# A change to a kernel

A Trainium2 kernel in raw Bass. Each change is traced through the code before it is run; then its result is given, and at the end why.

## The inputs

From the reference program:

~~~python
D_MODEL = 1024
BATCH = 1
SEQ = 256
DEPTH = 2
N_A_LAYERS = DEPTH // 2
N_B_LAYERS = DEPTH - N_A_LAYERS
N_DENSE = (DEPTH + 1) // 2
N_MOE = DEPTH // 2
D_RNN = D_MODEL
N_LRU_BLOCKS = 8
LRU_BW = D_RNN // N_LRU_BLOCKS
CONV_W = 4
LRU_C = 8.0
N_HEADS = 16
HEAD_DIM = 64
D_ATTN = N_HEADS * HEAD_DIM
Q_BLOCK = 128
D_FF = 2816
N_EXPERTS = 8
TOP_K = 2
D_EXP = 3584
EPS = 1e-6
kernel_name = "yoco_rglru_fox_moe_hybrid"
_drawn_inputs = setup_inputs
def setup_inputs(seed: int = 0) -> dict:
    key = jax.random.key(seed)
    ks = jax.random.split(key, 24)
    f32 = jnp.float32
    def nrm(k, shape, fan_in):
        return jax.random.normal(k, shape, f32) * (fan_in ** -0.5)
    x = jax.random.normal(ks[0], (BATCH, SEQ, D_MODEL), f32)
    norm_g = 1.0 + 0.02 * jax.random.normal(ks[1], (DEPTH, 2, D_MODEL), f32)
    lru_w_in = nrm(ks[2], (N_A_LAYERS, D_MODEL, 2 * D_RNN), D_MODEL)
    lru_conv_w = nrm(ks[3], (N_A_LAYERS, CONV_W, D_RNN), CONV_W)
    lru_conv_b = 0.02 * jax.random.normal(ks[4], (N_A_LAYERS, D_RNN), f32)
    lru_gate_w = nrm(ks[5], (N_A_LAYERS, 2, N_LRU_BLOCKS, LRU_BW, LRU_BW), LRU_BW)
    lru_gate_b = 0.1 * jax.random.normal(ks[6], (N_A_LAYERS, 2, D_RNN), f32)
    u = jax.random.uniform(ks[7], (N_A_LAYERS, D_RNN), f32, minval=0.9, maxval=0.999)
    s = u ** (1.0 / LRU_C)
    lru_lambda = jnp.log(s) - jnp.log1p(-s)
    lru_w_out = nrm(ks[8], (N_A_LAYERS, D_RNN, D_MODEL), D_RNN)
    kv_norm_g = 1.0 + 0.02 * jax.random.normal(ks[9], (D_MODEL,), f32)
    w_kvf = nrm(ks[10], (D_MODEL, 2 * D_ATTN + N_HEADS), D_MODEL)
    b_f = 3.0 + 0.5 * jax.random.normal(ks[11], (N_HEADS,), f32)
    fox_w_qg = nrm(ks[12], (N_B_LAYERS, D_MODEL, 2 * D_ATTN), D_MODEL)
    fox_w_o = nrm(ks[13], (N_B_LAYERS, D_ATTN, D_MODEL), D_ATTN)
    mlp_w_gu = nrm(ks[14], (N_DENSE, D_MODEL, 2 * D_FF), D_MODEL)
    mlp_w_down = nrm(ks[15], (N_DENSE, D_FF, D_MODEL), D_FF)
    moe_router = nrm(ks[16], (N_MOE, D_MODEL, N_EXPERTS), D_MODEL)
    moe_w_gu = nrm(ks[17], (N_MOE, N_EXPERTS, D_MODEL, 2 * D_EXP), D_MODEL)
    moe_w_down = nrm(ks[18], (N_MOE, N_EXPERTS, D_EXP, D_MODEL), D_EXP)
    final_norm_g = 1.0 + 0.02 * jax.random.normal(ks[19], (D_MODEL,), f32)
    return {"x": x, "norm_g": norm_g, "lru_w_in": lru_w_in, "lru_conv_w": lru_conv_w,
            "lru_conv_b": lru_conv_b, "lru_gate_w": lru_gate_w, "lru_gate_b": lru_gate_b,
            "lru_lambda": lru_lambda, "lru_w_out": lru_w_out, "kv_norm_g": kv_norm_g,
            "w_kvf": w_kvf, "b_f": b_f, "fox_w_qg": fox_w_qg, "fox_w_o": fox_w_o,
            "mlp_w_gu": mlp_w_gu, "mlp_w_down": mlp_w_down, "moe_router": moe_router,
            "moe_w_gu": moe_w_gu, "moe_w_down": moe_w_down, "final_norm_g": final_norm_g}
def setup_inputs(seed=0):
    import zlib
    import numpy as np
    out = dict(_drawn_inputs(seed))
    spreads = {}
    factors = {'kv_norm_g': 3.728, 'final_norm_g': 2.83}
    for name, (base, spread) in spreads.items():
        noise = np.random.default_rng([zlib.crc32(name.encode()), seed]).standard_normal(out[name].shape)
        drawn = base * np.exp(spread * noise) if base else spread * noise
        out[name] = __import__('jax').numpy.asarray(drawn.astype(out[name].dtype))
    for name, factor in factors.items():
        out[name] = (out[name] * factor).astype(out[name].dtype)
    return out
~~~

## The kernel

This version passes the check below. Parts that the changes do not touch are left out, as marked.

~~~python
from contextlib import ExitStack
import concourse.bass as bass
from concourse import mybir
P = 128
D = 1024
T = 256
NT = T // P
KD = D // P
NHEADS = 16
HD = D // NHEADS
D_FF = 2816
D_EXP = 3584
NE = 8
# ... lines 14 to 21 left out
HALF = D // 2
# ... lines 23 to 33 left out
CAP = 96
NG = CAP // 32
ROUNDS = 3
# ... lines 37 to 42 left out
WIDTH = 3 * (N0 + N1)
SHORT = 64
BY_COUNT = (0, 1, 4, 5, 3, 6, 7, 2)
PAD = 16
R_NORM, R_KVN, R_CB, R_CW, R_GB, R_LAM, R_END = 0, 32, 40, 48, 80, 96, 104
def yoco_kernel(nc, x_in, norm_g, lru_w_in, lru_conv_w, lru_conv_b, lru_gate_w, lru_gate_b, lru_lambda,
# ... lines 49 to 51 left out
    ALU, ACT, AX = mybir.AluOpType, mybir.ActivationFunctionType, mybir.AxisListType
    ctx = ExitStack()
    with ctx:
        def sb(name, shape, dt=f32, into=ctx):
            return into.enter_context(nc.sbuf_tensor(name, shape, dt))
        def sem(name):
            return ctx.enter_context(nc.semaphore(name))
        sb("pad_to_256_bytes", [P, 32])
        with ExitStack() as dense:
# ... lines 61 to 64 left out
            alt_parts = sb("alt_parts", [P, KD * 2 * T], f32r, dense)
        ring = sb("ring", [P, RING])
        hT = sb("hT", [P, WIDTH])
        y_sb = sb("y_sb", [P, D])
        sel_f = sb("sel_f", [P, NT, P])
        sb("pad_alt", [P, 384 - NT * P])
# ... lines 71 to 76 stand in the diff
        upto = sb("upto", [P, P])
        before = sb("before", [P, P])
        mask2 = sb("mask2", [P, 2 * P])
        iota = sb("iota", [P, P])
        rows = sb("rows", [P, P])
# ... lines 82 to 109 left out
        slot_n = sb("slot_n", [P, 1])
# ... lines 111 to 113 left out
        place = sb("place", [P, 2, 2, T])
# ... lines 115 to 134 left out
        with ExitStack() as att:
            k_T = sb("k_T", [P, KD, T], f32, att)
            q_T = sb("q_T", [P, KD, T], f32, att)
            v_sb = sb("v_sb", [P, NT, D], f32, att)
            f_s = sb("f_s", [NHEADS, 8, T], f32, att)
            c_neg = sb("c_neg", [P, T], f32r, att)
# ... lines 141 to 143 left out
        with ExitStack() as side:
# ... lines 145 to 149 left out
        with ExitStack() as ffn:
            hid_hi = sb("hid_hi", [P, 2, 512], f32r, ffn)
            hid_lo = sb("hid_lo", [P, 2, 512], f32r, ffn)
            silu = sb("silu", [P, WIDE], f32, ffn)
            hid = sb("hid", [P, WIDE], f32, ffn)
        with ExitStack() as moe:
            silu_e = sb("silu_e", [P, WIDTH], f32, moe)
# ... lines 157 to 169 stand in the diff
            sb("to_w_T", [P, WIDTH + NT * CAP - NT * D], f32, entry)
            sel = sb("sel", [P, NT + 1, CAP], f32, entry)
        with ExitStack() as last:
            y_hi = sb("y_hi", [P, D], f32r, last)
            y_lo = sb("y_lo", [P, D], f32r, last)
            sb("hid_e_and_sel_n", [P, 2 * WIDTH - 2 * D + NT * CAP], f32, last)
# ... lines 176 to 180 left out
        tok_ps = banks2[3][:, 0:NG * T]
# ... lines 182 to 186 left out
        bank = [banks2[i // 2][:, (i % 2) * 512:(i % 2 + 1) * 512] for i in range(8)]
        raw_full = [sem(f"raw_full{i}") for i in range(RAW)]
        hi_done, lo_done, unit_used = sem("hi_done"), sem("lo_done"), sem("unit_used")
        x0_loaded, x1_loaded, rows_loaded, bf_loaded, gatew_loaded = (sem(n) for n in ("x0_loaded", "x1_loaded", "rows_loaded", "bf_loaded", "gatew_loaded"))
        first_hi, first_lo, rstd0_ready, msq0_ready = sem("first_hi"), sem("first_lo"), sem("rstd0_ready"), sem("msq0_ready")
        smallw_loaded, gfin_loaded, stored = (sem(n) for n in ("smallw_loaded", "gfin_loaded", "stored"))
        blank, consts = sem("blank"), sem("consts")
        rows_T, cols_ready = sem("rows_T"), sem("cols_ready")
        small_hi, small_lo = sem("small_hi"), sem("small_lo")
        lam_abs, lam_exp = sem("lam_abs"), sem("lam_exp")
        sq_act, rstd_ready, xs_ready = (sem(n) for n in ("sq_act", "rstd_ready", "xs_ready"))
        ms_ready, rms_ready, xs_act_ready, w_part, d_part, hT_done = (sem(n) for n in ("ms_ready", "rms_ready", "xs_act_ready", "w_part", "d_part", "hT_done"))
        norm_T, act_hi_done, act_lo_done = sem("norm_T"), sem("act_hi_done"), sem("act_lo_done")
        link_v = sem("link_v")
        tap_ready, xc_ready, gates_done, half_ready = (sem(n) for n in ("tap_ready", "xc_ready", "gates_done", "half_ready"))
        sig_done, loga_ready, decay_done, bx_done, sqrt_done, gelu_done = (sem(n) for n in ("sig_done", "loga_ready", "decay_done", "bx_done", "sqrt_done", "gelu_done"))
        yl_ready, alt_hi_done, alt_lo_done, x_added = (sem(n) for n in ("yl_ready", "alt_hi_done", "alt_lo_done", "x_added"))
        silu_done, h_done, hid_hi_done, hid_lo_done = (sem(n) for n in ("silu_done", "h_done", "hid_hi_done", "hid_lo_done"))
        gate_copied, gate_added, up_half, up_copied, up_added, low_copied = (sem(n) for n in ("gate_copied", "gate_added", "up_half", "up_copied", "up_added", "low_copied"))
        f_done, f_abs, f_exp, c_blank, c_ready, c_hi_done, c_lo_done, c_sel_ready = (sem(n) for n in ("f_done", "f_abs", "f_exp", "c_blank", "c_ready", "c_hi_done", "c_lo_done", "c_sel_ready"))
        k_ready, v_ready, q_ready, tg_ready = (sem(n) for n in ("k_ready", "v_ready", "q_ready", "tg_ready"))
        s_done, s_ready, p_exp, p_norm, pt_done, pt_ready, pv_done, o_ready, g_done = (sem(n) for n in ("s_done", "s_ready", "p_exp", "p_norm", "pt_done", "pt_ready", "pv_done", "o_ready", "g_done"))
        logits_done, o_part, v1_ready, e_ready, mask_ready, rank_done, njobs_ready = (sem(n) for n in ("logits_done", "o_part", "v1_ready", "e_ready", "mask_ready", "rank_done", "njobs_ready"))
        src_ready, ranks_read, counts_read = sem("src_ready"), sem("ranks_read"), sem("counts_read")
# ... lines 211 to 217 stand in the diff
        down_0_full = [sem(f"down_0_full{i}") for i in range(2)]
        part_done = sem("part_done")
        x_final, out_ready, y_half, sq4_act, sq4_dve, ms4_ready = (sem(n) for n in ("x_final", "out_ready", "y_half", "sq4_act", "sq4_dve", "ms4_ready"))
        def cols256(w, c):
            return w.rearrange("(k p) n -> p k n", p=P)[:, :, bass.ds(c * 256, 256)]
        def square(w, col_half, k_half):
            return w.rearrange("(k p) n -> p k n", p=P)[:, 4 * k_half:4 * k_half + 4, HALF * col_half:HALF * col_half + HALF]
# ... lines 225 to 255 left out
        def down_fill(j, u, last=False):
# ... lines 257 to 263 left out
        def _(sp):
# ... lines 265 to 303 left out
            def step(j, e, e_next):
                for k in range(KD):
                    sp.wait_ge(unit_used, used_in(j, k - 7))
                    gate(j + 1, e_next, k)
                of_ring = 6 if isinstance(j, int) and j == 0 else 7
                for u in range(of_ring):
                    sp.wait_ge(unit_used, used_in(j, u + 2))
                    down(j, e, u)
                for k in range(KD):
                    sp.wait_ge(unit_used, used_in(j, 9 + min(k, of_ring - 1)))
                    up(j + 1, e_next, k)
            def keep_half(rr):
                into = (down_0[:], xs[:].rearrange("p t d -> p (t d)"))[rr]
                sp.dma_start(into, e_dn[0][:, 6, 2 * D * rr:2 * D * rr + 2 * D]).then_inc(down_0_full[rr], 16)
# ... lines 318 to 361 left out
        def _(pool):
# ... lines 363 to 382 left out
            g.iota(slot_n[:], [[1, 1]], base=0, channel_multiplier=1,
                   allow_small_or_imprecise_dtypes=True).then_inc(slots_ready, 1)
            for t, ready in enumerate((rstd0_ready, rstd_ready)):
                pool.wait_ge(sq_act, t + 1)
                g.tensor_scalar(msq[:, 0, t:t + 1], ss[:, 0, t:t + 1], 1.0 / D, EPS, ALU.mult, ALU.add).then_inc(msq0_ready, 1)
# ... lines 388 to 390 left out
            pool.dma_start(wf_raw[:], w_kvf.rearrange("(k p) n -> p k n", p=P)[:, :, 2 * D:]).then_inc(smallw_loaded, 16)
# ... lines 392 to 437 left out
        def _(act):
            a = nc.scalar
            def split_hi(u, n=0):
# ... lines 441 to 443 left out
                a.activation(split_of(u)[0][:, :], raw[:, u % RAW, :], ACT.Copy).then_inc(hi_done, 1)
            def squares(t):
                a.activation(xs[:, t, :], x[:, t, :], ACT.Square, accum_out=ss[:, 0, t:t + 1]).then_inc(sq_act, 1)
            def norm_hi(gain, hi):
                for c in range(KD):
                    if c % 2 == 0:
                        act.wait_ge(norm_T, c // 2 + 1)
                    a.activation(hi[:, c, :], bank[c // 2][:, (c % 2) * T:(c % 2 + 1) * T], ACT.Copy,
                                 scale=cols[:, gain + c:gain + c + 1]).then_inc(act_hi_done, 1)
            def block_hi(n, t, gain, hi):
                for c in range(KD):
# ... lines 455 to 457 left out
                    a.activation(hi[:, c, t * P:(t + 1) * P], bank[4 + c // 2][:, lo:lo + P], ACT.Copy,
                                 scale=cols[:, gain + c:gain + c + 1]).then_inc(act_hi_done, 1)
# ... lines 460 to 474 left out
            a.activation(by_chunk_half(w_hi[:, 0, :], 0), by_chunk_half(raw[:, 0, :], 0), ACT.Copy).then_inc(first_hi, 1)
            act.wait_ge(cols_ready, 1)
            norm_hi(R_NORM, act_hi)
            a.activation(by_chunk_half(w_hi[:, 0, :], 1), by_chunk_half(raw[:, 0, :], 1), ACT.Copy).then_inc(hi_done, 1)
            split_hi(1)
            act.wait_ge(lam_abs, 1)
            a.activation(lam_s[:, 1, :], lam_s[:, 0, :], ACT.Exp, scale=-1.0).then_inc(lam_exp, 1)
# ... lines 482 to 488 left out
            def gate_tanhs(j):
                act.wait_ge(half_ready, 1)
                for c in (2 * j, 2 * j + 1):
# ... lines 492 to 494 left out
                    a.activation(th[:, c, :], bank[c % 4][:, 0:T], ACT.Tanh, scale=0.5, bias=half_gb[:, c:c + 1]).then_inc(sig_done, 1)
                    a.activation(i_sb[:, j % 2, c % 2, :], bank[c % 4][:, T:2 * T], ACT.Tanh, scale=0.5,
                                 bias=half_gb[:, KD + c:KD + c + 1]).then_inc(sig_done, 1)
            def decays(h):
                part = slice(4 * h, 4 * h + 4)
                act.wait_ge(loga_ready, h + 1)
                a.activation(decay[:, part, :], th[:, part, :], ACT.Exp, scale=-2.0).then_inc(decay_done, 1)
                act.wait_ge(decay_done, 2 * h + 1)
                a.activation(th[:, part, :], th[:, part, :], ACT.Tanh).then_inc(decay_done, 1)
            def half_sqrt(h):
                part = slice(4 * h, 4 * h + 4)
                act.wait_ge(decay_done, 2 * h + 2)
                a.activation(th[:, part, :], th[:, part, :], ACT.Sqrt, scale=0.25).then_inc(sqrt_done, 1)
# ... lines 508 to 511 left out
            def gated_hi(c):
                act.wait_ge(yl_ready, c + 1)
                a.activation(alt_hi[:, 2 * c:2 * c + 2, :], gelu[:, 2 * c:2 * c + 2, :], ACT.Copy).then_inc(alt_hi_done, 1)
# ... lines 515 to 544 left out
            a.activation(wf_hi[:], wf_raw[:], ACT.Copy).then_inc(small_hi, 1)
# ... lines 546 to 553 left out
            def gate_copy(u_gate, n):
                act.wait_ge(unit_used, units(u_gate, n) + 1)
                a.activation(gate_sum, gate_parts[:, :, 1, :], ACT.Copy).then_inc(gate_copied, 1)
# ... lines 557 to 560 left out
            def ff_hid(u_up, n, p, m):
                for f in range(2):
# ... lines 563 to 566 left out
                    a.activation(up_sum[:, f, :], up_parts[:, f, 1, :], ACT.Copy).then_inc(up_copied, 1)
                    act.wait_ge(h_done, 2 * p + f)
                    a.activation(hid_hi[:, m % 2, f * T:(f + 1) * T], hid[:, f * T:(f + 1) * T], ACT.Copy).then_inc(hid_hi_done, 1)
# ... lines 570 to 573 left out
            a.activation(hid_hi[:, 0, :].rearrange("p (k n) -> p k n", k=2), first_hid_T, ACT.Copy).then_inc(hid_hi_done, 1)
# ... lines 575 to 599 left out
            for k in range(1, 13):
                if k == 2:
                    act.wait_ge(act_lo_done, 5 * KD)
                    for c in range(KD):
                        a.activation(act_hi[:, c, :], bank[4 + c // 2][:, (c % 2) * T:(c % 2 + 1) * T], ACT.Copy,
                                     scale=cols[:, R_NORM + 2 * KD + c:R_NORM + 2 * KD + c + 1]).then_inc(act_hi_done, 1)
                if k == 12:
                    exps(0)
                if k == 5:
                    act.wait_ge(f_abs, 1)
                    a.activation(f_s[:, 2, :], f_s[:, 1, :], ACT.Exp, scale=-1.0).then_inc(f_exp, 1)
                if k == 9:
                    act.wait_ge(c_ready, 1)
                    act.wait_ge(c_blank, 1)
                    for row in (0, 64):
                        a.activation(c_neg[row:row + NHEADS, :], f_s[:, 0, :], ACT.Copy, scale=-1.0).then_inc(c_hi_done, 1)
                if k in (2, 4):
                    half = (k - 2) // 2
                    act.wait_ge(unit_used, U_V + k)
                    for t in range(NT):
                        a.activation(v_sb[:, t, HALF * half:HALF * half + HALF], bank[2 * half + t][:], ACT.Copy).then_inc(v_ready, 1)
                if 5 <= k <= 8:
                    act.wait_ge(unit_used, U_V + k)
                    a.activation(k_T[:, 2 * (k - 5):2 * (k - 5) + 2, :], unit_parts[(k - 5) % 2][:, :, 1, :],
                                 ACT.Copy).then_inc(low_copied, 1)
                if 9 <= k <= 11:
                    act.wait_ge(unit_used, U_V + k)
                    a.activation(q_T[:, 2 * (k - 9):2 * (k - 9) + 2, :], unit_parts[(k - 9) % 2][:, :, 1, :],
                                 ACT.Copy, scale=HD ** -0.5).then_inc(low_copied, 1)
                if k == 12:
                    act.wait_ge(unit_used, U_V + k)
                    a.activation(q_T[:, 6:8, :], bank[7][:].rearrange("p (c n) -> p c n", c=2), ACT.Copy, scale=HD ** -0.5).then_inc(q_ready, 1)
                if k < 12:
                    split_hi(U_V + k + LEAD)
            def probs_T(i):
# ... lines 635 to 637 left out
                a.activation(prob_T[:], banks2[1][:].rearrange("p (e n) -> p e n", e=2)[:, :, 0:3 * P], ACT.Copy).then_inc(pt_ready, 1)
            def out_gate(i):
# ... lines 640 to 643 left out
                a.activation(tg[:, i, :], bank[6 + i % 2][:, 0:T], ACT.Tanh, scale=0.5).then_inc(tg_ready, 1)
            def heads_hi(i):
                act.wait_ge(o_ready, i + 1)
                a.activation(alt_hi[:, i, :], q_T[:, i, :], ACT.Copy, scale=0.5).then_inc(alt_hi_done, 1)
# ... lines 648 to 663 left out
            def copy_xT(t, half):
                act.wait_ge(xT_done, 2 * t + half + 1)
                a.activation(x_T[:, 4 * half:4 * half + 4, t * P:(t + 1) * P], bank[6 + t][:].rearrange("p (c n) -> p c n", c=4),
                             ACT.Copy).then_inc(xT_copied, 1)
            def source(t):
                act.wait_ge(rstd3_ready, t + 1)
                a.activation(x_rs[:, t, :], x[:, t, :], ACT.Copy, scale=rstd3[:, t:t + 1]).then_inc(src_ready, 1)
# ... lines 671 to 676 left out
            for c in (0, 1, 4, 5):
                act.wait_ge(gathered, c // 2 + 1)
                a.activation(tokT[:, :, c, :], bank[4 + c // 2][:, (c % 2) * CAP:(c % 2 + 1) * CAP].rearrange("p (g m) -> p g m", g=NG), ACT.Copy,
                             scale=cols[:, R_NORM + 3 * KD + c:R_NORM + 3 * KD + c + 1]).then_inc(tok_act, 1)
            def expert_silu(j, short=False):
                act.wait_ge(part_done, 4 * j + 1)
                a.activation(silu_e[:, AB0:AB1], ab0_ps, ACT.Silu).then_inc(e_silu, 1)
                if short:
# ... lines 685 to 687 left out
                a.activation(silu_e[:, AB1:C0].rearrange("p (b n) -> p b n", b=2), ab1_ps, ACT.Silu).then_inc(e_silu, 2 if short else 1)
                if not short:
                    act.wait_ge(unit_used, gate_used(j))
                    a.activation(silu_e[:, C0:WIDTH], c_ps, ACT.Silu).then_inc(e_silu, 1)
            def copy_y(j, short=False):
                act.wait_ge(unit_used, used_in(j, 15))
                for half in range(2):
                    last = a.activation(y_sb[0:64, HALF * half:HALF * half + HALF], y_ab_ps[64 * half:64 * half + 64, :], ACT.Copy)
# ... lines 696 to 701 stand in the diff
                act.wait_ge(v1_ready, 1)
                for t in range(NT):
                    a.activation(route[:, 5, t, :], route[:, 0, t, :], ACT.Exp, bias=rcol[:, 0, t:t + 1]).then_inc(e_ready, 1)
            exponentials()
            a.activation(scrap[:], ident[:, 0:1], ACT.Silu)
            expert_silu(0)
            act.wait_ge(njobs_ready, 1)
# ... lines 709 to 727 stand in the diff
            for n, (t, half) in enumerate(((0, 0), (1, 0), (0, 1))):
                w = slice(HALF * half, HALF * half + HALF)
                act.wait_ge(x_final, n + 1)
                a.activation(xs[:, t, w], x[:, t, w], ACT.Square, scale=1.0 / 32, accum_out=ms4[:, half, t:t + 1]).then_inc(sq4_act, 1)
        @block.vector
        def _(dve):
# ... lines 734 to 739 left out
            def split_lo(u, n=0):
                dve.wait_ge(hi_done, units(u, n) + 1)
                v.tensor_tensor(split_of(u)[1][:, :], raw[:, u % RAW, :], split_of(u)[0][:, :].bitcast(f32),
                                ALU.subtract).then_inc(lo_done, 1)
            def norm_lo(before, gain, hi, lo, first_bank=0, chunks=range(KD)):
                for c in chunks:
                    if c % 2 == 0:
                        dve.wait_ge(act_hi_done, before + c + 2)
                    v.scalar_tensor_tensor(out=lo[:, c, :], in0=bank[first_bank + c // 2][:, (c % 2) * T:(c % 2 + 1) * T],
                                           scalar=cols[:, gain + c:gain + c + 1], in1=hi[:, c, :].bitcast(f32),
                                           op0=ALU.mult, op1=ALU.subtract).then_inc(act_lo_done, 1)
            def block_lo(n, t, gain, hi, lo, chunks=range(KD)):
                for c in chunks:
# ... lines 753 to 755 left out
                    v.scalar_tensor_tensor(out=lo[:, c, t * P:(t + 1) * P], in0=bank[4 + c // 2][:, at:at + P],
                                           scalar=cols[:, gain + c:gain + c + 1], in1=hi[:, c, t * P:(t + 1) * P].bitcast(f32),
                                           op0=ALU.mult, op1=ALU.subtract).then_inc(act_lo_done, 1)
# ... lines 759 to 776 left out
            def block1_scale(n):
                dve.wait_ge(rms_ready, 2 * n)
                v.tensor_scalar(xs[:, 1, 0:HALF], x[:, 1, 0:HALF], rstd[:, n, 1:2], None, ALU.mult).then_inc(xs_ready, 1)
# ... lines 780 to 809 left out
            v.tensor_tensor(*first_unit(0), ALU.subtract).then_inc(first_lo, 1)
            norm_lo(0, R_NORM, act_hi, act_lo)
            dve.wait_ge(hi_done, 1)
            v.tensor_tensor(*first_unit(1), ALU.subtract).then_inc(lo_done, 1)
# ... lines 814 to 819 left out
            def gated_lo(c):
                part = slice(2 * c, 2 * c + 2)
                dve.wait_ge(alt_hi_done, c + 1)
                v.tensor_tensor(alt_lo[:, part, :], gelu[:, part, :], alt_hi[:, part, :].bitcast(f32), ALU.subtract).then_inc(alt_lo_done, 1)
# ... lines 824 to 913 left out
            def ff_hid(p, m):
                for f in range(2):
# ... lines 916 to 924 left out
                    v.tensor_tensor(hid_lo[:, m % 2, part], hid[:, part], hid_hi[:, m % 2, part].bitcast(f32),
                                    ALU.subtract).then_inc(hid_lo_done, 1)
# ... lines 927 to 932 left out
            v.tensor_tensor(hid_lo[:, 0, :].rearrange("p (k n) -> p k n", k=2), first_hid_T,
                            hid_hi[:, 0, :].bitcast(f32).rearrange("p (k n) -> p k n", k=2), ALU.subtract).then_inc(hid_lo_done, 1)
# ... lines 935 to 951 left out
            v.tensor_tensor(wf_lo[:], wf_raw[:], wf_hi[:].bitcast(f32), ALU.subtract).then_inc(small_lo, 1)
# ... lines 953 to 987 left out
            for k in range(1, 12):
# ... lines 989 to 1013 left out
                if k == 10:
                    dve.wait_ge(c_hi_done, 2)
                    for row in (32, 96):
                        v.scalar_tensor_tensor(out=c_neg[row:row + NHEADS, :], in0=f_s[:, 0, :], scalar=-1.0,
                                               in1=c_neg[0:NHEADS, :].bitcast(f32), op0=ALU.mult, op1=ALU.subtract).then_inc(c_lo_done, 1)
# ... lines 1019 to 1047 left out
            def heads_lo(i):
                dve.wait_ge(alt_hi_done, 4 + i + 1)
                v.scalar_tensor_tensor(out=alt_lo[:, i, :], in0=q_T[:, i, :], scalar=0.5, in1=alt_hi[:, i, :].bitcast(f32),
                                       op0=ALU.mult, op1=ALU.subtract).then_inc(alt_lo_done, 1)
# ... lines 1052 to 1085 left out
            def first_expert(t):
                dve.wait_ge(rank_done, t + 1)
                link(v.tensor_tensor(slot0[:, t:t + 1], route[:, OFF, t, 0:1], rank_ps[t][:, 0:1], ALU.add))
                v.tensor_scalar(sel[:, 2 * t, :], iota[:, 0:CAP], slot0[:, t:t + 1], None, ALU.is_equal).then_inc(sel_built, 1)
# ... lines 1090 to 1171 left out
            def expert_products(j, short=False):
# ... lines 1173 to 1175 left out
                for part, (at, n, ps) in enumerate(((AB0, N0, bank[0:2]), (AB1, N1, bank[2:4]), (C0, N0, bank[4:5]), (C1, N1, bank[5:6]))):
                    if short and part >= 2:
                        continue
                    if part == (1 if short else 2):
# ... lines 1180 to 1185 left out
                    if part != 2:
                        last.then_inc(e_h, 2 if short and part else 1)
            def expert_transposes(j, short=False):
                dve.wait_ge(e_h, 3 * j + 3)
                n = C0 if short else WIDTH
                v.transpose(hT[:, 0:n], hid_e[:, 0:n]).then_inc(e_hT, 1)
            def copy_y(j):
                dve.wait_ge(y_free_a, j + 1)
                for half in range(2):
# ... lines 1195 to 1201 stand in the diff
            def transpose_tokens(j, half):
                if half == 0:
                    dve.wait_ge(tok_gathered, j)
                else:
                    dve.wait_ge(unit_used, used_in(j - 1, 0))
                of_chunks = lambda tile: tile.rearrange("p (g c) -> p g c", g=NG)[:, :, 4 * 32 * half:4 * 32 * half + 4 * 32]
                v.transpose(of_chunks(tokT[:].rearrange("p g k m -> p (g k m)")), of_chunks(tok_ps)).then_inc(tok_dve, 1)
            def job_selection(j, rows_of):
                v.tensor_scalar(row_n[:], rows_of, -float(CAP), None, ALU.add).then_inc(sel_n_built, 1)
                dve.wait_ge(sel_n_built, 3 * j - 2)
                for t in range(NT):
                    last = v.tensor_scalar(sel_n[:, t, :], iota[:, 0:CAP], row_n[:, 0, t:t + 1], None, ALU.is_equal)
                last.then_inc(sel_n_built, 1)
                dve.wait_ge(sel_n_built, 3 * j - 1)
                for t in range(NT):
                    last = v.scalar_tensor_tensor(out=sel_n[:, t, :], in0=iota[:, 0:CAP], scalar=row_n[:, 1, t:t + 1], in1=sel_n[:, t, :],
                                                  op0=ALU.is_equal, op1=ALU.add)
                last.then_inc(sel_n_built, 1)
            def place_by_column():
                expert_gates()
                of_rows = lambda n: gain_bc[:, n * HALF:n * HALF + HALF].rearrange("p (c t m) -> p c t m", c=2, t=NT)
                for n, of_token in enumerate((row_f[:, 0, :, :], gate_t[:])):
                    for c in range(2):
                        for t in range(NT):
                            last = v.tensor_scalar(of_rows(n)[:, c, t, :], ident[:], of_token[:, c, t:t + 1], None, ALU.mult)
                last.then_inc(diag_built, 1)
            def copy_places():
# ... lines 1229 to 1242 stand in the diff
                expert_products(j, short)
                if ahead:
                    transpose_tokens(j + 1, 1)
                expert_transposes(j, short)
                if ahead >= 2:
                    job_selection(j + 2, row_n[:])
                if ahead == 3:
                    copy_places()
                    dve.wait_ge(place_ready, 1)
                    dve.wait_ge(slots_ready, 1)
                if ahead:
                    weights_by_slot(j)
            def last_selection():
                for t in range(NT):
                    for at in (0, SHORT):
                        last = v.tensor_scalar(sel_f[:, t, at:at + SHORT], iota[:, 0:SHORT], slot_l[:, t:t + 1], None, ALU.is_equal)
                last.then_inc(sell_built, 1)
            def expert_gates():
# ... lines 1261 to 1263 left out
                link(v.tensor_reduce(rcol[:, 3, :], both(GATE), AX.X, ALU.add))
# ... lines 1265 to 1273 left out
                link(v.tensor_reduce(gate_l[:], both(GATE), AX.X, ALU.add))
                link(v.tensor_tensor(gate_l[:], gate_l[:], rcol[:, 1, :], ALU.mult))
            v.tensor_copy(route[:, EQ, 1, :], rank_ps[1]).then_inc(ranks_read, 1)
            for c in (2, 3, 6, 7):
                dve.wait_ge(gathered, c // 2 + 1)
                v.tensor_scalar(tokT[:, :, c, :], bank[4 + c // 2][:, (c % 2) * CAP:(c % 2 + 1) * CAP].rearrange("p (g m) -> p g m", g=NG), cols[:, R_NORM + 3 * KD + c:R_NORM + 3 * KD + c + 1],
# ... lines 1280 to 1286 left out
            dve.wait_ge(rows_ready, 1)
            job_selection(1, row_f[:, 0, :, :])
            place_by_column()
            expert_hid(0, ahead=3)
            dve.wait_ge(njobs_ready, 1)
            middle = dve.value_load(rounds[0:1, 0:1], min_val=1, max_val=NE * (ROUNDS - 1) + 1)
# ... lines 1293 to 1299 stand in the diff
                add_y(i + 2)
                expert_hid(i + 3)
# ... lines 1302 to 1308 stand in the diff
            expert_hid(middle + 5, ahead=1)
            copy_y(middle + 5)
            add_y(middle + 5)
            expert_hid(middle + 6, short=True, ahead=0)
            dve.wait_ge(sell_T, 1)
            v.tensor_copy(sel_T[:], bank[4][:, 0:T]).then_inc(selT_ready, 1)
            dve.wait_ge(y_added, 2 * (middle + 6))
            def last_y_lo(half):
                w = slice(HALF * half, HALF * half + HALF)
                dve.wait_ge(yhi_done, half + 1)
                v.tensor_tensor(y_lo[:, w], y_half_ps[half], y_hi[:, w].bitcast(f32), ALU.subtract).then_inc(ylo_done, 1)
            def add_last(t, half):
                w = slice(HALF * half, HALF * half + HALF)
# ... lines 1322 to 1344 left out
        def _(pe):
            t_ = nc.tensor
# ... lines 1347 to 1431 left out
            t_.transpose(bank[7][:, 0:R_END], rows[0:R_END, :], ident[0:R_END, 0:R_END]).then_inc(rows_T, 1)
# ... lines 1433 to 1632 left out
            def rank_of_block0():
                transpose_half(1, 0)
                pe.wait_ge(mask_ready, 1)
                t_.matmul(bank[0][:, 0:NE], before[:], m0, start=True, stop=True).then_inc(rank_done, 1)
# ... lines 1637 to 1663 left out
            t_.matmul(bank[2][:, 0:NE], before[:], m1, start=False, stop=True).then_inc(rank_done, 1)
            t_.matmul(bank[3][:, 0:NE], ones[:, 0:P], m0, start=True, stop=False)
            t_.matmul(bank[3][:, 0:NE], ones[:, 0:P], m1, start=False, stop=True).then_inc(total_done, 1)
# ... lines 1667 to 1672 left out
            def wide_unit(fill, k, short=False, before=None):
# ... lines 1674 to 1677 left out
                for part in range(2 if short else 3):
# ... lines 1679 to 1686 left out
                    elif k == KD - 1:
                        last.then_inc(part_done, 2 if short else 1)
# ... lines 1689 to 1733 left out
            def gather_tokens(j, short=False):
                pe.wait_ge(sel_n_built, 3 * j)
                pe.wait_ge(xsg_ready, NT)
                for g in range(SHORT // 32 if short else NG):
                    for t in range(NT):
                        for q in range(4):
                            last = t_.matmul(tok_ps[32 * q:32 * q + 32, T * g:T * g + T], sel_n[:, t, 32 * g:32 * g + 32],
                                             xs_g[:, t, T * q:T * q + T], start=t == 0, stop=t == NT - 1)
                last.then_inc(tok_gathered, 1)
# ... lines 1743 to 1757 stand in the diff
                    if first and k == 5:
                        spread_places()
                    wide_unit(gate_fill(j + 1, k), k, next_short, (lambda part: pe.wait_ge(e_h, 3 * j + part + 1)) if k == 0 else None)
                if first:
                    pe.wait_ge(place_ready, 1)
                pe.wait_ge(e_hT, j + 1)
# ... lines 1764 to 1778 stand in the diff
            def last_job(j):
                pe.wait_ge(y_added, 2 * j)
                pe.wait_ge(e_hT, j + 1)
                for u in range(6):
                    if u == 2:
                        pe.wait_ge(e_h, 3 * j + 3)
                        pe.wait_ge(sell_built, 1)
                        for t in range(NT):
                            last = t_.transpose(bank[4][:, t * P:(t + 1) * P], sel_f[:, t, :], ident[:])
# ... lines 1788 to 1797 left out
            for k in range(KD):
                pe.wait_ge((tok_act, tok_dve)[k // 2 % 2], 2 * (k // 4) + k % 2 + 1)
                wide_unit(gate_fill(0, k), k, False, first_waits if k == 0 else None)
            for k in range(KD):
                if k == 4:
                    gather_tokens(1, True)
# ... lines 1804 to 1817 stand in the diff
                pe.wait_ge(yhi_done, half + 1)
                pe.wait_ge(selT_ready, 1)
                for t in range(NT):
                    t_.matmul(bank[2 * t + half], sel_T[:, t * P:(t + 1) * P], y_hi[:, w], start=True, stop=False)
                pe.wait_ge(ylo_done, half + 1)
                for t in range(NT):
                    t_.matmul(bank[2 * t + half], sel_T[:, t * P:(t + 1) * P], y_lo[:, w], start=False, stop=True).then_inc(scattered, 1)
# ... lines 1825 to 1827 left out
def kernel(**inputs):
# ... lines 1829 to 1837 left out
    out = nc.dram_tensor("out_0", (1, T, D), mybir.dt.float32, kind="ExternalOutput").ap()
# ... lines 1839 to 1841 left out
~~~

## The check

Each version is built for the chip and then run in the instruction-level simulator with its race detector on. The run must end, and the outputs must be finite and agree with the reference within bounds. A version can fail by a data race, a semaphore race, a deadlock, NaN or inf, wrong values, a read of memory that it has not written, or a refusal by the build. The simulator fills memory that was never written with NaN and refuses most reads of bytes that still belong to an earlier tile.

## Change 1, to the kernel above

~~~diff
--- before.py
+++ after.py
@@ -71,6 +71,8 @@
         act_hi, act_lo, alt_hi, alt_lo = (tile[:].rearrange("p (k h n) -> p k h n", k=KD, h=2)[:, :, h, :]
                                           for tile in (act_parts, alt_parts) for h in range(2))
         x = sb("x", [P, NT, D])
+        with ExitStack() as placed:
+            y_parts = sb("y_parts", [P, 2, D], f32r, placed)
         xs = sb("xs", [P, NT, D])
         ident = sb("ident", [P, P])
         ones = sb("ones", [P, T])
@@ -157,13 +159,17 @@
             hid_e = sb("hid_e", [P, WIDTH], f32, moe)
             sel_n = sb("sel_n", [P, NT, CAP], f32, moe)
             w_T = sb("w_T", [P, 2, T], f32, moe)
-            sb("pad_w_T", [P, NG * T - NT * CAP - 2 * T], f32, moe)
+            slot_gate = sb("slot_gate", [P, 1], f32, moe)
+            sb("pad_w_T", [P, NG * T - NT * CAP - 2 * T - 8], f32, moe)
             down_0 = sb("down_0", [P, 2 * D], f32, moe)
             gain_bc = sb("gain_bc", [P, D], f32, moe)
             xs_g = sb("xs_g", [P, NT, D], f32, moe)
             yc_part = sb("yc_part", [P, 512], f32, moe)
             sb("pad_yc", [P, 64], f32, moe)
             tokT = sb("tokT", [P, NG, KD, 32], f32, moe)
+        with ExitStack() as picked:
+            sb("to_gain", [P, 2 * WIDTH + NG * T + 2 * D], f32, picked)
+            slot_of = sb("slot_of", [P, T], f32r, picked)
         with ExitStack() as entry:
             sb("router_and_heads", [P, WIDTH], f32, entry)
             x_rs = sb("x_rs", [P, NT, D], f32, entry)
@@ -211,7 +217,7 @@
         sq3_dve, rstd3_ready, xT_done, xT_copied, total_done, ranks_copied, pool_link = (sem(n) for n in ("sq3_dve", "rstd3_ready", "xT_done", "xT_copied", "total_done", "ranks_copied", "pool_link"))
         sel_built, sel_blank, gathered, tok_act, tok_dve = (sem(n) for n in ("sel_built", "sel_blank", "gathered", "tok_act", "tok_dve"))
         gmoe_loaded, xsg_ready, rows_ready = (sem(n) for n in ("gmoe_loaded", "xsg_ready", "rows_ready"))
-        tok_gathered, sel_n_built, y_free_a, y_free_d, y_placed, y_added, w_built, slots_ready, diag_built, place_done, place_ready = (sem(n) for n in ("tok_gathered", "sel_n_built", "y_free_a", "y_free_d", "y_placed", "y_added", "w_built", "slots_ready", "diag_built", "place_done", "place_ready"))
+        tok_gathered, sel_n_built, y_free_a, y_free_d, y_placed, y_added, w_built, y_part_hi, y_part_lo, slots_ready, diag_built, place_done, place_ready = (sem(n) for n in ("tok_gathered", "sel_n_built", "y_free_a", "y_free_d", "y_placed", "y_added", "w_built", "y_part_hi", "y_part_lo", "slots_ready", "diag_built", "place_done", "place_ready"))
         sell_built, sell_T, selT_ready, yhi_done, ylo_done, scattered = (sem(n) for n in ("sell_built", "sell_T", "selT_ready", "yhi_done", "ylo_done", "scattered"))
         e_silu, e_h, e_hT = (sem(n) for n in ("e_silu", "e_h", "e_hT"))
         slot_full = [sem(f"slot_full{i}") for i in range(KD)]
@@ -696,6 +702,12 @@
                 if not short:
                     last = a.activation(yc_part[0:64, :], y_c_ps[64:128, :], ACT.Copy)
                 last.then_inc(y_free_a, 1)
+            def y_high(j, sums, short=False):
+                act.wait_ge(y_free_a, j + 1)
+                act.wait_ge(y_free_d, sums)
+                act.wait_ge(w_built, 4 * j + 3)
+                n = SHORT if short else CAP
+                a.activation(y_parts[0:n, 0, :], y_sb[0:n, :], ACT.Copy, scale=slot_gate[0:n, 0:1]).then_inc(y_part_hi, 1)
             def step(j, next_short=False):
                 expert_silu(j + 1, next_short)
             def exponentials():
@@ -709,19 +721,26 @@
             middle = act.value_load(rounds[0:1, 0:1], min_val=1, max_val=NE * (ROUNDS - 1) + 1)
             step(0, next_short=True)
             copy_y(0)
+            y_high(0, 1)
             step(1)
             copy_y(1, short=True)
+            y_high(1, 1, True)
             with act.Fori(0, middle) as i:
                 step(i + 2)
                 copy_y(i + 2)
+                y_high(i + 2, i + 2)
             step(middle + 2, next_short=True)
             copy_y(middle + 2)
+            y_high(middle + 2, middle + 2)
             step(middle + 3)
             copy_y(middle + 3, short=True)
+            y_high(middle + 3, middle + 2, True)
             step(middle + 4)
             copy_y(middle + 4)
+            y_high(middle + 4, middle + 3)
             step(middle + 5, next_short=True)
             copy_y(middle + 5)
+            y_high(middle + 5, middle + 4)
             for half in range(2):
                 act.wait_ge(y_half, 3 + half)
                 a.activation(y_hi[:, HALF * half:HALF * half + HALF], y_half_ps[half], ACT.Copy).then_inc(yhi_done, 1)
@@ -1195,7 +1214,13 @@
                     of = slice(32 * half, 32 * half + 32)
                     last = v.tensor_tensor(y_sb[64:CAP, HALF * half:HALF * half + HALF], y_c_ps[of, :], yc_part[of, :], ALU.add)
                 last.then_inc(y_free_d, 1)
-            def add_y(j):
+            def y_low(j, short=False):
+                dve.wait_ge(y_part_hi, j + 1)
+                n = SHORT if short else CAP
+                v.scalar_tensor_tensor(out=y_parts[0:n, 1, :], in0=y_sb[0:n, :], scalar=slot_gate[0:n, 0:1], in1=y_parts[0:n, 0, :].bitcast(f32),
+                                       op0=ALU.mult, op1=ALU.subtract).then_inc(y_part_lo, 1)
+            def add_y(j, short=False):
+                y_low(j, short)
                 for t in range(NT):
                     dve.wait_ge(y_placed, 2 * j + t + 1)
                     v.tensor_tensor(x[:, t, :], banks2[3][:], x[:, t, :], ALU.add).then_inc(y_added, 1)
@@ -1229,14 +1254,19 @@
                 dve.wait_ge(place_done, 1)
                 v.tensor_copy(place[:].rearrange("p n c m -> p (n c m)"), banks2[3][:]).then_inc(place_ready, 1)
             def weights_by_slot(j):
-                dve.wait_ge(w_built, 2 * j)
+                dve.wait_ge(w_built, 4 * j)
                 for c in range(2):
                     last = v.scalar_tensor_tensor(out=w_T[0:CAP, c, :], in0=place[0:CAP, 0, c, :], scalar=slot_n[0:CAP, 0:1], in1=place[0:CAP, 1, c, :],
                                                   op0=ALU.is_equal, op1=ALU.mult)
                 last.then_inc(w_built, 1)
-                dve.wait_ge(w_built, 2 * j + 1)
-                v.tensor_scalar(slot_n[:], slot_n[:], float(CAP), None, ALU.add)
-                v.tensor_tensor(w_T[0:CAP, 0, :], w_T[0:CAP, 0, :], w_T[0:CAP, 1, :], ALU.add).then_inc(w_built, 1)
+                dve.wait_ge(w_built, 4 * j + 1)
+                v.tensor_scalar(slot_of[0:CAP, :], place[0:CAP, 0, 0, :], slot_n[0:CAP, 0:1], None, ALU.is_equal)
+                v.tensor_reduce(slot_gate[0:CAP, :], w_T[0:CAP, :, :].rearrange("p c m -> p (c m)"), AX.X, ALU.add).then_inc(w_built, 1)
+                dve.wait_ge(w_built, 4 * j + 2)
+                v.scalar_tensor_tensor(out=slot_of[0:CAP, :], in0=place[0:CAP, 0, 1, :], scalar=slot_n[0:CAP, 0:1], in1=slot_of[0:CAP, :].bitcast(f32),
+                                       op0=ALU.is_equal, op1=ALU.add).then_inc(w_built, 1)
+                dve.wait_ge(w_built, 4 * j + 3)
+                v.tensor_scalar(slot_n[:], slot_n[:], float(CAP), None, ALU.add).then_inc(w_built, 1)
             def expert_hid(j, short=False, ahead=2):
                 if ahead:
                     transpose_tokens(j + 1, 0)
@@ -1293,7 +1323,7 @@
             copy_y(0)
             add_y(0)
             expert_hid(1, short=True)
-            add_y(1)
+            add_y(1, True)
             expert_hid(2)
             with dve.Fori(0, middle) as i:
                 copy_y(i + 2)
@@ -1302,7 +1332,7 @@
             copy_y(middle + 2)
             add_y(middle + 2)
             expert_hid(middle + 3, short=True)
-            add_y(middle + 3)
+            add_y(middle + 3, True)
             expert_hid(middle + 4)
             copy_y(middle + 4)
             add_y(middle + 4)
@@ -1743,15 +1773,16 @@
             def place_y(j, t, short=False):
                 n = SHORT if short else CAP
                 for half in range(2):
-                    last = t_.matmul(bank[6 + half], w_T[0:n, 0, t * P:(t + 1) * P], y_sb[0:n, HALF * half:HALF * half + HALF],
-                                     start=True, stop=True)
+                    for part in range(2):
+                        last = t_.matmul(bank[6 + half], slot_of[0:n, t * P:(t + 1) * P], y_parts[0:n, part, HALF * half:HALF * half + HALF],
+                                         start=part == 0, stop=part == 1)
                 last.then_inc(y_placed, 1)
             def spread_places():
                 pe.wait_ge(diag_built, 1)
                 for n in range(2):
                     last = t_.matmul(bank[6 + n], ones[:, 0:P], gain_bc[:, n * HALF:n * HALF + HALF], start=True, stop=True)
                 last.then_inc(place_done, 1)
-            def step(j, sums, short=False, next_short=False, more=True, short_ahead=False, first=False):
+            def step(j, short=False, next_short=False, more=True, short_ahead=False, first=False):
                 for k in range(KD):
                     if k % 4 == 0:
                         pe.wait_ge(tok_dve, 4 + 2 * j + 1 + k // 4)
@@ -1764,15 +1795,14 @@
                 for u in range(7):
                     down(None if first and u == 6 else down_fill(j, u), u, short)
                 for k in range(KD):
-                    if k == 1:
-                        pe.wait_ge(y_free_a, j + 1)
-                        pe.wait_ge(y_free_d, sums)
-                        pe.wait_ge(w_built, 2 * j + 2)
+                    if k == 2:
+                        pe.wait_ge(w_built, 4 * j + 3)
+                        pe.wait_ge(y_part_lo, j + 1)
                         place_y(j, 0, short)
-                    if k == 3:
+                    if k == 4:
                         pe.wait_ge(y_added, 2 * j + 1)
                         place_y(j, 1, short)
-                    if more and k == 5:
+                    if more and k == 6:
                         pe.wait_ge(y_added, 2 * j + 2)
                         gather_tokens(j + 2, short_ahead)
                     wide_unit(up_fill(j + 1, k), k, next_short, (lambda part: pe.wait_ge(e_silu, 3 * j + 3 + part + 1)) if k == 0 else None)
@@ -1804,14 +1834,14 @@
                 wide_unit(up_fill(0, k), k, False, (lambda part: pe.wait_ge(e_silu, part + 1)) if k == 0 else None)
             pe.wait_ge(njobs_ready, 1)
             middle = pe.value_load(rounds[0:1, 0:1], min_val=1, max_val=NE * (ROUNDS - 1) + 1)
-            step(0, 1, next_short=True, first=True)
-            step(1, 1, short=True)
+            step(0, next_short=True, first=True)
+            step(1, short=True)
             with pe.Fori(0, middle) as i:
-                step(i + 2, i + 2)
-            step(middle + 2, middle + 2, next_short=True)
-            step(middle + 3, middle + 2, short=True)
-            step(middle + 4, middle + 3, short_ahead=True)
-            step(middle + 5, middle + 4, next_short=True, more=False)
+                step(i + 2)
+            step(middle + 2, next_short=True)
+            step(middle + 3, short=True)
+            step(middle + 4, short_ahead=True)
+            step(middle + 5, next_short=True, more=False)
             last_job(middle + 6)
             for half in range(2):
                 w = slice(HALF * half, HALF * half + HALF)
~~~

### Trace

1. Hunks in order.
 - `y_parts` [P,2,D] f32r is allocated in a closed stack just before `xs`, so it takes the bytes of `xs` (2·1024·4 = 8192 bytes each).
 - `slot_gate` [P,1] follows `w_T`, and its pad shrinks by 8 floats. `slot_of` [P,T] f32r is laid at an offset inside the moe region.
 - Semaphores `y_part_hi` and `y_part_lo` are new.
 - ACT gains `y_high` after each `copy_y`. DVE gains `y_low` at the head of `add_y`.
 - `weights_by_slot` goes from 2 to 4 increments of `w_built`, and builds `slot_of` and `slot_gate`.
 - `place_y` does two accumulating matmuls per bank (6, 7).
 - PE `step` loses `sums`, and its insertions move from k = 1, 3, 5 to 2, 4, 6.

2. Layout. The pad is 768 − 192 − 512 − 8 = 56 floats, which is positive. With a 32-byte slot for `slot_gate`, w_T + gate + pad = 512 + 8 + 56 = 576 floats, the old 512 + 64, so `down_0` stays put. `to_gain` is 2·WIDTH + 768 + 2048 floats, exactly the start of `gain_bc` (silu_e, hid_e, 768, down_0). Thus `slot_of` is `gain_bc[:, 0:256]`. The region does not grow; two semaphores are added.

3. Are the diagonals in `gain_bc` still needed when `slot_of` is first written? `spread_places` reads them on PE and increments `place_done`. In `expert_hid(0, ahead=3)`, `copy_places()` waits `place_done, 1` and `weights_by_slot(0)` comes after it. Those readers are finished. Whether a late load of the final gain also lands in `gain_bc` stands in left-out lines; the printed ones show none.

4. `xs` aliasing. `keep_half(1)` loads half of down unit 6 into `xs`, and step 0 uses it through `down(None if first and u == 6 ...)`. The first write to `y_parts` is `y_high(0, 1)`, behind ACT's `copy_y(0)`, which waits `used_in(0, 15)`: 8 gate and 7 down units. The matmuls on `xs` are among them and TensorE matmuls complete in order. DVE's `y_low(0)` follows `y_part_hi` ≥ 1, so it inherits this. At the tail, ACT squares write `xs` after `x_final`, which comes after the last placement (`y_added` 2·(middle+6) is awaited first). Both ends are ordered.

5. `w_built` by hand.
 - j=0: wait 0; w_T products give 1; wait 1; `slot_of` first compare and reduce give 2; wait 2; the second compare gives 3; wait 3; `slot_n` update gives 4.
 - j=1 waits 4, and ends at 8. A middle j=7 spans 28 to 32. The last is j=middle+5.
 - The `tensor_scalar` into `slot_of` has no increment of its own. The reduce issued after it on VectorE's strict FIFO carries one, and the next instruction waits for it, with a DVE op between producer and consumer. The Trainium skill's VectorE page counts either the semaphore or one intervening DVE op as removing the stale read; both are present.
 - `slot_n` is updated only after all three comparisons and is read next behind `4 * j`.

6. `y_high(j, sums)` values against `y_free_d`. DVE `copy_y` runs for 0, for each i+2, then for middle+2, middle+4, middle+5. Counts: job 0 gives 1; job 1 adds none, argument 1; i=0 gives 2, argument i+2 = 2; i=3 gives 5, argument 5; middle+2 gives middle+2; middle+3 keeps middle+2; middle+4 gives middle+3; middle+5 gives middle+4. Every argument matches. `y_free_a` gets one per job, so `j + 1` matches.

7. The PE waits removed are `y_free_a`, `y_free_d` and `w_built 2j+2`. Is PSUM 6/7 still drained before `place_y` restarts it? `y_part_lo ≥ j+1` follows `y_part_hi ≥ j+1`, which follows `y_free_a ≥ j+1` and `y_free_d ≥ sums`. The drains therefore precede by that chain, and `w_built 4j+3` covers `slot_of`.

8. Overwrites of the new buffers.
 - `y_parts` in job j+1: ACT waits `used_in(j+1, 15)`, behind the `place_y(j, ·)` matmuls on the PE queue; DVE waits `y_part_hi`.
 - `slot_of` for j+1: `weights_by_slot(j+1)` follows `add_y(j)`, which waits `y_placed` 2j+2.
 - `slot_gate`: `y_high(j)` has finished by `y_part_hi`, and `y_low(j)` by the `y_part_lo` → `y_placed` chain.
 - `y_sb`: ACT's next copy waits units that PE issues after `y_part_lo` ≥ j+1, so `y_low(j)` has read it. DVE's own write of rows 64:96 waits `y_free_a`.
 - `y_low(j)` reads rows 64:96 that DVE wrote; `y_part_hi` rests on `y_free_d`, so that write is complete.

9. Could the longer chain close a cycle? At step j, k=2, PE needs `y_low(j)`. That needs ACT `copy_y(j)` (downs done) after `expert_silu(j+1)` (gates j+1 done earlier in the step), and DVE `expert_hid(j)`, whose up units ran in step j−1. Its token transpose needs gather j+1, issued at k=6 of step j−1 after `y_added` 2j, which DVE produced before `expert_hid(j)`. For j=0, `gather_tokens(1, True)` runs before the steps and `spread_places` at gate k=5. For middle+5 `more=False` skips the gather; `y_part_lo` reaches middle+6 as awaited. No wait depends on later work.

10. Moving the gather to k=6: it uses `tok_ps` in banks 6 and 7, after `y_added` 2j+2 has drained the second placement. `transpose_tokens` waits on `tok_gathered` and `used_in`, not on a k. Unit k=7 writes the expert banks, 0 to 5 as `expert_products` shows.

11. Arithmetic. `slot_of` is 0/1, exact in f32r. `slot_gate` sums gate × match over both choices; a slot holds one token, so it is that gate. high = round(y·g), low = y·g − high. The placement sums high and low: `start=part == 0` clears per bank, and the banks are separate. This equals the old gated sum. Short jobs use rows 0:64 in all three places. Idle slots have gate 0 with `y_sb` rows written, as before.

12. Legality. Stationary and moving operands are both f32r, K ≤ 96, M = 128, N = 512, one bank. The ACT Copy with a [n,1] scale matches `norm_hi`'s form. DVE inputs start at partition 0, in one quadrant, and are all in SBUF. `step` calls no longer pass `sums`, matching the signature.

13. Weighing. The riskiest new access is `slot_of` over `gain_bc`, closed for its printed users by `dve.wait_ge(place_done, 1)`; next is `y_parts` over `xs`, closed by `used_in(j, 15)` at j=0. The remaining doubt is an unseen load into `gain_bc` and the 32-byte slot size. The expected result is a pass.

Verdict before the run: it passes the check (chance of passing: 80 in 100).

### Result

The version passed the check. It also gave the right result on a Trainium2 chip.

## Why change 1 passed

A near version failed with a data race:

~~~text
RaceCondition: Single-core race (core 0)
WRITE(down_0) without proper synchronization with prior op READ(c_neg) which is PE instruction #1956, but this WRITE is only synchronized with PE instructions through #1907. The current op is SDMA packets on HWDGE queue of SP (qSPDynamicHW) engines 0,1,2,3,4,5,6,7,8,9,10,11,12,13,14,15 (#68 on engine 0).
Prior Instruction I-6757 :  PE Matmult wait:S[s_ready]>=2 out=[dt.float32@bank0_1_set:[[1024, 128], [1, 128]]] in=[dt.float32r@c_neg_set:[[256, 64], [1, 128]], dt.float32r@c_sel_set+128:[[1024, 64], [1, 128]]] start_tensor_calc=True stop_tensor_calc=False tile_size=(64, 128) tile_position=(0, 0) 
[cut]
~~~

From that version to this one (the hunks that bear on the fault; 3 others are left out):

~~~diff
--- before.py
+++ after.py
@@ -161,5 +161,5 @@
             w_T = sb("w_T", [P, 2, T], f32, moe)
             slot_gate = sb("slot_gate", [P, 1], f32, moe)
-            sb("pad_w_T", [P, NG * T - NT * CAP - 2 * T - 1], f32, moe)
+            sb("pad_w_T", [P, NG * T - NT * CAP - 2 * T - 8], f32, moe)
             down_0 = sb("down_0", [P, 2 * D], f32, moe)
             gain_bc = sb("gain_bc", [P, D], f32, moe)
~~~

The easiest place to break was an address. `slot_gate` [P,1] is inserted ahead of `down_0`, and these tiles overlie the attention tiles. `c_neg` starts after `k_T`, `q_T`, `v_sb` and `f_s`, four tiles of 2048 floats: float 8192. `down_0` ended at 2·WIDTH + 768 + 2048. WIDTH's terms are left out, but with 2688 (inferred) that end is exactly 8192, flush against `c_neg`.

The near version's pad was `NG * T - NT * CAP - 2 * T - 1`, 63 floats. If `slot_gate` takes a 32-byte slot and 252 bytes round to 256, gate plus pad occupy 8 + 64 = 72 floats against the old 64. `down_0` then slides 32 bytes into `c_neg`. The early SP load that fills it, likely `sp.dma_start(into, ...)` in `keep_half(0)`, has no wait for the attention matmuls that read `c_neg`. That matches the message: the `down_0` write was synchronized with PE only through #1907, and the read is #1956.

The passing line subtracts 8: 56 + 8 = 64, so `down_0` keeps its place. The deciding rule, no write to bytes with a prior read by another engine without proper synchronization, comes from the message. The slot rounding is inferred from the two runs and the language's 32-byte padding of SBUF tiles.

The trace in hindsight. The forecast was right. Step 2 decided it: pad 768 − 192 − 512 − 8 = 56, and 512 + 8 + 56 = 576, so `down_0` stays put. It did not name `c_neg` as the neighbour that makes a shift fatal. The open doubt about the 32-byte slot is answered by the pair of runs taken with the stated 32-byte padding, since the runs alone show that the slot is rounded up but not its exact size; the doubt about an unseen load into `gain_bc` is settled for the simulator by the pass, and the chip gave the right result separately. Step 3 rested partly on left-out lines, and said so.

To carry over. When a small tile is inserted into an overlaid SBUF region, subtract its allocated slot size from the pad rather than its element count, and check which tile lies just past each early-loaded tile that follows.
